# A change to a kernel

A Trainium2 kernel in raw Bass. Each change is traced through the code before it is run; then its result is given, and at the end why.

## The inputs

From the reference program:

~~~python
D_MODEL = 1024
BATCH = 1
SEQ = 2048
DEPTH = 2
CTX_LEN = 256
GRID_W = 64
EPS = 1e-6
N_DIR = 2
W_BRANCH = D_MODEL // 4
D_MIX = 4 * W_BRANCH
ML_HEADS = 4
ML_DH = W_BRANCH // ML_HEADS
ML_CHUNK = 128
DA_HEADS = 4
DA_V = W_BRANCH // DA_HEADS
DA_QK = DA_V // 2
Q_BLOCK = 128
ROPE_BASE = 10000.0
ROPE_AXIS = DA_QK // 2
SSM_HEADS = 4
SSM_P = W_BRANCH // SSM_HEADS
SSM_D_INNER = SSM_HEADS * SSM_P
SSM_GROUPS = 2
SSM_N = 128
SSM_CONV = 3
SSM_CHUNK = 128
SSM_XBC = SSM_D_INNER + 2 * SSM_GROUPS * SSM_N
HG_HEADS = 4
HG_DK = W_BRANCH // HG_HEADS
HG_DV = W_BRANCH // HG_HEADS
HG_CHUNK = 16
D_IN = sum(n for _, n in SEGMENTS)
kernel_name = "hybrid_mlstm_diffattn_ssd_hgrn2_prefix_dit"
F32 = jnp.float32
~~~

The reference program's inputs, by name, type and shape:

~~~text
x: float32 [1, 2048, 1024]
c: float32 [1, 1024]
ctx: float32 [1, 256, 1024]
c_ctx: float32 [1024]
w_mod: float32 [2, 1024, 3072]
b_mod: float32 [2, 3072]
norm_g: float32 [2, 1024]
w_in: float32 [2, 1024, 4632]
w_out: float32 [2, 1024, 1024]
ml_gate_b: float32 [2, 2, 2, 4]
ml_norm_g: float32 [2, 256]
da_lambda: float32 [2, 4, 32]
da_norm_g: float32 [2, 64]
ss_conv_w: float32 [2, 3, 768]
ss_conv_b: float32 [2, 768]
ss_dt_bias: float32 [2, 2, 4]
ss_a_log: float32 [2, 2, 4]
ss_d: float32 [2, 4]
ss_norm_g: float32 [2, 256]
hg_lower: float32 [2, 2, 256]
hg_norm_g: float32 [2, 256]
final_g: float32 [1024]
~~~

## The kernel

This version passes the check below. Parts that the changes do not touch are left out, as marked.

~~~python
from contextlib import ExitStack
import math
import numpy as np
import concourse.bass as bass
from concourse import mybir
F32 = mybir.dt.float32
BF16 = mybir.dt.bfloat16
ALU = mybir.AluOpType
ACT = mybir.ActivationFunctionType
AX = mybir.AxisListType
P = 128
D = 1024
SEQ = 2048
CTX = 256
DEPTH = 2
KT = D // P
CT = CTX // P
NT = (SEQ + CTX) // P
# ... lines 19 to 110 left out
class Kernel:
    def __init__(self, nc, ins, out, preset=()):
        self.preset = preset; self.nc, self.x, self.out, self.tag = nc, ins, out, "all"
        a = {name: nc.dram_tensor(name, shape, F32, kind="ExternalInput" if name in preset else "Internal").ap()
# ... lines 115 to 117 left out
        self.qa, self.qb = [nc.dram_tensor(name, (NT, P, 2 * H * P), BF16, kind="Internal").ap() for name in ("qa", "qb")]
# ... lines 119 to 129 left out
def modulation(k):
    nc = k.nc
    with ExitStack() as c:
        w = [k.sb(c, f"wm{b}", [P, KT, 512]) for b in range(2)]
        cc = k.sb(c, "cc", [P, 2, KT])
        t0 = k.sb(c, "t0", [P, 2, KT])
# ... lines 136 to 141 left out
        s = k.sems(c, "w_in0 w_in1 w_free small_in mod_mm mod_out act_step dve_step stores_done sigma_e sc_ready lb_e lb_l turns")
        with nc.Block() as block:
            @block.sync
            def _(sp):
# ... lines 146 to 154 left out
                for l in range(DEPTH):
                    wl = k.x["w_mod"][l].rearrange("(k p) n -> p k n", p=P)
                    with sp.Fori(0, 3) as i:
                        for b in range(2):
                            hold(sp, s["w_free"], i * 2 + (l * 6 + b + 1), s["turns"])
                            sp.dma_start(w[b][:], wl[:, :, bass.ds((i * 2 + b) * 512, 512)]).then_inc(s[f"w_in{b}"], 16)
# ... lines 161 to 172 left out
            def _(act):
                act.preload_act_table_set(TABLES)
                act.wait_ge(s["small_in"], 16 * 8)
                nc.scalar.activation(t0[:], cc[:], ACT.Exp, scale=-1.0).then_inc(s["sigma_e"], 1)
# ... lines 177 to 181 left out
            def _(dve):
# ... lines 183 to 188 left out
                st.then(nc.vector.tensor_scalar(t0[:], t0[:], 1.0, None, ALU.add))
                st.then(nc.vector.reciprocal(t0[:], t0[:]))
                nc.vector.tensor_tensor(sc[:].rearrange("p k a -> p a k"), cc[:], t0[:], ALU.mult).then_inc(s["sc_ready"], 1)
# ... lines 192 to 198 left out
                for l in range(DEPTH):
                    with dve.Fori(0, 3) as i:
                        for b in range(2):
# ... lines 202 to 204 left out
                            o = k.mod[:, l, bass.ds(m0, 4), :]
                            nc.vector.tensor_tensor(o, ps[b][:, 0:8].rearrange("p (m a) -> p m a", a=2),
                                                    bm[:, l, bass.ds(m0, 4)].unsqueeze(2).to_broadcast([P, 4, 2]),
# ... lines 208 to 224 left out
def hold(sp, sem, value, turns):
    sp.wait_ge(sem, value)
    sp.sem_inc(turns, 1)
def layer_input(k, l):
    if l == 0:
        return (k.x["ctx"][0].rearrange("(t p) n -> t p n", p=P), k.x["x"][0].rearrange("(t p) n -> t p n", p=P))
    return k.stream[0:CT], k.stream[CT:NT]
def projection(k, l):
# ... lines 233 to 239 left out
    order = sorted(gated)
    with ExitStack() as c:
# ... lines 242 to 255 left out
        s = k.sems(c, "w_in x_free small_in g_ready xn_ready xT_mm hT_ready block_mm act_step dve_step "
                      "exp_done e_free copied gated_done lf_neg lf_log lf_key kk_ready lf_neg2 lf_log2 lf_done "
                      + " ".join(f"bank_free{b}" for b in range(RING)) + " " + " ".join(f"st{n}" for n in range(10))
                      + " st_row0 st_row1 st_dt st_kk turns")
        own = list(s.values())
        s.update(k.queue_sems)
        def rounds(eng):
            for kind, first, n in ((1, 0, 1), (0, 1, (NT - CT) // 2)):
                with eng.Fori(0, n) as i:
                    yield i + first, kind, i * 2
        with nc.Block() as block:
            @block.gpsimd
            def _(gp):
# ... lines 269 to 271 left out
                for r, kind, i in rounds(gp):
                    for b in range(2):
                        gp.wait_ge(s["x_free"], r * 2 + (b + 1))
                        gp.dma_start(xt[b][:], (xc_ if kind else xl)[i + b]).then_inc(s[f"x_in{b}"], 16)
            @block.sync
            def _(sp):
# ... lines 278 to 287 left out
                for r, kind, i in rounds(sp):
                    for b in range(2):
                        t = r * 2 + b
                        for n, (c0, w) in enumerate(BLOCKS):
                            if plain[n] and n != 8:
                                hold(sp, s["copied"], r * 18 + (b * 9 + sum(bool(plain[m]) for m in range(n + 1))), s["turns"])
                            if n in gated:
                                hold(sp, s["gated_done"], r * 10 + (b * 5 + order.index(n) + 1), s["turns"])
                            if n == 8:
                                hold(sp, s["lf_done"], r * 2 + (b + 1), s["turns"])
                                hold(sp, s["kk_ready"], r * 2 + (b + 1), s["turns"])
# ... lines 299 to 313 left out
            def _(pe):
# ... lines 315 to 332 left out
                for r, kind, i in rounds(pe):
# ... lines 334 to 344 left out
            def _(act):
# ... lines 346 to 349 left out
                for r, kind, i in rounds(act):
# ... lines 351 to 402 left out
            def _(dve):
# ... lines 404 to 409 left out
                def modulate(r, b, kind):
                    dve.wait_ge(s["xT_mm"], r * 2 + (b + 1))
                    dve.sem_inc(s["x_free"], 1)
                    for q in range(KT):
                        ins = nc.vector.tensor_scalar(hT[b][:, q], ps[5 + q // 4][:, (q % 4) * P:(q % 4 + 1) * P],
                                                      G[:, q, kind:kind + 1], k.mod[:, l, q, kind:kind + 1],
                                                      ALU.mult, ALU.add)
                    ins.then_inc(s["hT_ready"], 1)
                for r, kind, i in rounds(dve):
                    modulate(r, 0, kind)
                    for b in range(2):
                        for n in range(10):
                            c0, w = BLOCKS[n]
                            if n == 5 and b == 0:
                                modulate(r, 1, kind)
# ... lines 425 to 468 left out
        self.place, self.per = {}, {}
# ... lines 470 to 492 left out
def gates(k, l):
    nc = k.nc
    with ExitStack() as c:
# ... lines 496 to 500 left out
        t0 = k.sb(c, "t0", [P, NT, 16])
# ... lines 502 to 509 left out
        R = k.sb(c, "R", [H, 2, 2, NT, P])
# ... lines 511 to 516 left out
        s = k.sems(c, "loaded raw_done e_done gate_done row_mm row_copied m_done mt_mm mt_copied end_mm end_copied "
                      "sum_mm arg_ready out_ready stored dve_step act_step gp_ready a_ready")
        col = lambda n: GT[:, :, GC[n]:GC[n] + 8]
        jobs = [(kind, d, q) for kind in range(2) for d in range(2) for q in range((NT + 3) // 4)]
        with nc.Block() as block:
            @block.sync
            def _(sp):
# ... lines 524 to 533 left out
                for d in range(2):
                    sp.dma_start(k.gr[:, 0, 4 * d:4 * d + 4].rearrange("t h p -> h t p"), NM[:, d]).then_inc(s["stored"], 16)
                    sp.dma_start(k.gr[:, 1, 4 * d:4 * d + 4].rearrange("t h p -> h t p"), R[:, 0, d]).then_inc(s["stored"], 16)
                sp.wait_ge(s["out_ready"], 1)
                sp.dma_start(k.gt.rearrange("t p n -> p t n"), GT[:]).then_inc(s["stored"], 16)
                sp.wait_ge(s["stored"], 16 * 5)
# ... lines 540 to 543 left out
            def _(dve):
# ... lines 545 to 547 left out
                for d in range(2):
                    h = slice(4 * d, 4 * d + 4)
                    V.tensor_tensor(li[:, :, h], gi[:, :, h], gb[:, d, 0].unsqueeze(1).to_broadcast([P, NT, H]), ALU.add)
                    V.tensor_tensor(t0[:, :, h], gi[:, :, 8 + 4 * d:12 + 4 * d],
                                    gb[:, d, 1].unsqueeze(1).to_broadcast([P, NT, H]), ALU.add)
                st.then(V.tensor_tensor(t0[:, :, 8:16], gd[:], dtb[:].unsqueeze(1).to_broadcast([P, NT, 8]), ALU.add))
                V.scalar_tensor_tensor(t1[:], t0[:], -1.0, t0[:], ALU.mult, ALU.min).then_inc(s["raw_done"], 1)
                dve.wait_ge(s["e_done"], 1)
                st.then(V.scalar_tensor_tensor(col("lf"), t0[:, :, 0:8], 0.0, t2[:], ALU.min, ALU.subtract))
# ... lines 557 to 562 left out
                st.then(V.scalar_tensor_tensor(col("dt"), t0[:, :, 8:16], 0.0, t2[:], ALU.max, ALU.add))
# ... lines 564 to 568 left out
                st.then(V.tensor_tensor_scan(f(M[:, 1, 0:CT])[:, ::-1], f(R[:, 1, 1, 0:CT])[:, ::-1],
                                             f(R[:, 0, 1, 0:CT])[:, ::-1], 0.0, ALU.add, ALU.max))
                st.then(V.tensor_tensor_scan(f(M[:, 1, CT:NT])[:, ::-1], f(R[:, 1, 1, CT:NT])[:, ::-1],
                                             f(R[:, 0, 1, CT:NT])[:, ::-1], M[:, 1, 0, 0:1], ALU.add, ALU.max))
# ... lines 573 to 579 left out
                st.then(V.tensor_copy(ms[:, CT:NT - 1, 4:8], me[:, CT + 1:NT, 4:8]))
# ... lines 581 to 595 left out
                V.tensor_tensor(col("ws"), col("ws"), col("dt"), ALU.mult).then_inc(s["out_ready"], 1)
            @block.scalar
            def _(act):
# ... lines 599 to 607 left out
                for n, (kind, d, q) in enumerate(jobs):
                    act.wait_ge(s["row_mm"], n + 1)
                    w = min(4, NT - 4 * q) * P
                    A(R[:, kind, d, 4 * q:4 * q + w // P].rearrange("h t p -> h (t p)"), ps[n % 4][0:H, 0:w], ACT.Copy) \
# ... lines 612 to 630 left out
            def _(pe):
# ... lines 632 to 634 left out
                for n, (kind, d, q) in enumerate(jobs):
                    if n >= 4:
                        pe.wait_ge(s["row_copied"], n - 3)
                    src = GT[:, :, GC["lf"]:GC["lf"] + 8] if kind else li[:]
# ... lines 639 to 661 left out
def tile_rounds(eng, backward):
    for first, n, base in ((0, 1, 0), (CT, (NT - CT) // 2, CT)):
        with eng.Fori(0, n) as i:
            for b in range(2):
                number = i * 2 + (first + b)
                yield number, (i * -2 + (base + 2 * n - 1 - b) if backward else number), b
# ... lines 668 to 740 left out
def states(k, l):
    nc = k.nc
    NLOAD = 9
    with ExitStack() as c:
# ... lines 745 to 755 left out
        S = [k.sb(c, f"S{b}", [P, STW]) for b in range(2)]
# ... lines 757 to 759 left out
        s = k.sems(c, "consts_in memsets zero_rows in0 in1 tile_done dve_step conv_gp conv_sum conv_exp conv_done "
                      "st_exp st_weighted st_stored0 st_stored1 xc_stored turns new_state act_step pe_step")
# ... lines 762 to 764 left out
        with nc.Block() as block:
            @block.sync
            def _(sp):
# ... lines 768 to 774 left out
                for slot, row in () if "xbc" in k.preset else ((1, 0), (CT, P + 1), (CT + 1, 0), (NT, P + 1)):
                    sp.dma_start(k.xbc[slot, row:row + 1], zero[:]).then_inc(s["zero_rows"], 16)
                sp.wait_ge(s["zero_rows"], 64) if "xbc" not in k.preset else None
                for n, t, b in tile_rounds(sp, True):
                    hold(sp, s["tile_done"], n * ENG + ENG, s["turns"])
# ... lines 780 to 868 left out
def mixing(k, l):
# ... lines 870 to 877 left out
    with ExitStack() as c:
# ... lines 879 to 887 left out
        S = two("S", [P, STW])
# ... lines 889 to 925 left out
        s = k.sems(c, "consts_in memsets in0 in1 tile_done dve_step act_step gp_step turns st_exp st_weighted "
# ... lines 927 to 938 left out
        with nc.Block() as block:
            @block.sync
            def _(sp):
# ... lines 942 to 945 left out
                for n, t, b in tile_rounds(sp, False):
                    hold(sp, s["tile_done"], n * ENG + ENG, s["turns"])
# ... lines 948 to 1294 left out
QG = 4
# ... lines 1296 to 1298 left out
def attention_keys(k, l, c, KA, KB, va):
    nc = k.nc
    ENG = 3
    with ExitStack() as c2:
# ... lines 1303 to 1315 left out
        s = k.sems(c2, "memsets in0 in1 v_in tile_done dve_step rotated high rest_ready mid low turn_mm qa_ready "
                       "k_copied qa_stored qb_stored turns act_step")
        NLOAD = 2
        with nc.Block() as block:
            @block.sync
            def _(sp):
# ... lines 1322 to 1326 left out
                for n, t, b in tile_rounds(sp, False):
                    hold(sp, s["tile_done"], n * ENG + ENG, s["turns"])
# ... lines 1329 to 1333 left out
            def _(gp):
                gp.memset(va[:, :, :, DH:DH + 1], 1.0)
                gp.memset(sQB[:, :, 2:4], 0.0)
                gp.memset(sKB[:, :, 2:4], 0.0).then_inc(s["turns"], 1)
                gp.wait_ge(s["turns"], 1)
                gp.memset(sKB[:, :, 2, 0:3], 1.0).then_inc(s["memsets"], 1)
            @block.vector
            def _(dve):
# ... lines 1342 to 1345 left out
                for n, t, b in tile_rounds(dve, False):
# ... lines 1347 to 1364 left out
                    for a, dst in ((0, KA), (1, KB)):
                        dve.wait_ge(s["turn_mm"], n * 3 + (a + 1))
                        V.tensor_copy(dst[:, :, bass.ds(t * P, P)],
# ... lines 1368 to 1373 left out
            def _(act):
                act.preload_act_table_set(TABLES)
                A = nc.scalar.activation
                act.sem_inc(s["qa_stored"], 16)
                act.sem_inc(s["qb_stored"], 16)
                act.wait_ge(s["memsets"], 1)
                for n, t, b in tile_rounds(act, False):
                    act.wait_ge(s["tile_done"], n * ENG + 2 * ENG)
                    act.wait_ge(s["rotated"], n + 1)
                    act.wait_ge(s["qb_stored"], n * 16 + 16)
                    rf = rot[:].rearrange("p a h x f -> p a h (x f)")
                    twice = lambda a: a.unsqueeze(2).to_broadcast([P, HM, 2, DQ])
                    A(sQA[:, :, 0:2], twice(rf[:, 0]), ACT.Copy)
                    A(sQA[:, :, 3], rf[:, 0], ACT.Copy)
                    A(sKA[:, :, 0:4:2], twice(rf[:, 1]), ACT.Copy)
                    A(sKB[:, :, 0], rf[:, 1], ACT.Copy).then_inc(s["high"], 1)
                    act.wait_ge(s["rest_ready"], n + 1)
                    A(sQA[:, :, 2], r1[:, 0], ACT.Copy)
                    A(sQB[:, :, 1], r1[:, 0], ACT.Copy)
                    A(sKA[:, :, 1], r1[:, 1], ACT.Copy)
                    A(sKB[:, :, 1], r1[:, 1], ACT.Copy).then_inc(s["mid"], 1)
                    act.wait_ge(s["low"], n + 1)
                    act.dma_start(k.qb[t], sQB[:].rearrange("p h a n -> p (h a n)")).then_inc(s["qb_stored"], 16)
                    act.wait_ge(s["turn_mm"], n * 3 + 3)
                    act.wait_ge(s["qa_stored"], n * 16 + 16)
                    A(oQA[:], k.bank[2][:].bitcast(BF16), ACT.Copy).then_inc(s["qa_ready"], 1)
                    act.wait_ge(s["qa_ready"], n + 1)
                    act.dma_start(k.qa[t], oQA[:]).then_inc(s["qa_stored"], 16)
                    act.sem_inc(s["tile_done"], 1)
                act.wait_ge(s["qa_stored"], 16 * (NT + 1))
                act.wait_ge(s["qb_stored"], 16 * (NT + 1))
            @block.tensor
            def _(pe):
                for n, t, b in tile_rounds(pe, False):
                    pe.wait_ge(s["tile_done"], n * ENG + 2 * ENG)
                    pe.wait_ge(s["low"], n + 1)
                    for a, src in enumerate((sKA, sKB, sQA)):
                        for h in range(HM):
                            ins = nc.tensor.transpose(k.bank[a][:].bitcast(BF16)[:, h * P:(h + 1) * P],
                                                      src[:, h].rearrange("p a n -> p (a n)"), idb[:])
                        ins.then_inc(s["turn_mm"], 1)
                    pe.wait_ge(s["turn_mm"], n * 3 + 3)
                    pe.sem_inc(s["tile_done"], 1)
        k.clear(s.values())
def attention(k, l):
    nc = k.nc
    lam_init = 0.8 - 0.6 * math.exp(-0.3 * l)
    scale = DQ ** -0.5
    with ExitStack() as c:
        KA = k.sb(c, "KA", [P, HM, NT * P], BF16)
        KB = k.sb(c, "KB", [P, HM, NT * P], BF16)
        va = k.sb(c, "va", [P, NT, H, DH + 1])
        attention_keys(k, l, c, KA, KB, va)
        k.tag += "m"
        two = lambda name, shape, dt=F32: [k.sb(c, f"{name}{b}", shape, dt) for b in range(2)]
        QA = two("QA", [P, QG, HM * P], BF16)
        QB = two("QB", [P, QG, HM * P], BF16)
        QT = two("QT", [P, QG * P], BF16)
        PT = [k.sb(c, f"PT{b}", [P, QG * P]) for b in range(3)]
        mxp = two("mxp", [P, QG, 3])
        mneg = two("mneg", [P, QG])
        mr = two("mr", [P, QG])
        rd = k.sb(c, "rd", [P, QG])
        om = two("om", [P, QG, DH])
        o = k.sb(c, "o", [P, QG, 256])
        sq = k.sb(c, "sq", [P, QG, 256])
        z = two("z", [P, QG, 256])
        ssq = k.sb(c, "ssq", [P, QG * H])
        gr = k.sb(c, "gr", [P, DH])
        lv = k.sb(c, "lv", [P, 4, DQ])
        lm = k.sb(c, "lm", [P, 4])
        eps = k.sb(c, "eps", [P, 1])
        idb = k.sb(c, "idb", [P, P], BF16)
        s = k.sems(c, "consts_in memsets in0 in1 dve_step act_step turns lam_dot lam_exp mx_mm mx_read qb_ready qt_mm "
                      "qt_copied st_mm exp_done pv_mm pv_read gp_step ssq_ready rstd_ready out_ready stored group_done ready")
        LAT = (QG, list(range(NT)), [(0, 1024), (1024, 2048), (2048, NT * P)])
        CTXG = (CT, list(range(CT)), [(0, CTX)])
        per = lambda shape: {"mx": HM * shape[0] * len(shape[2]), "hm": HM, "kt": HM * len(shape[1]), "one": 1}
        base = per(CTXG) if l == 0 else {"mx": 0, "hm": 0, "kt": 0, "one": 0}
        zero = {"mx": 0, "hm": 0, "kt": 0, "one": 0}
        NLOAD = 3
        def groups(eng):
            if l == 0:
                yield CTXG, (lambda kind, i: i), 0, 0, 0, 0
            with eng.Fori(0, (NT - CT) // (2 * QG)) as i:
                for b in range(2):
                    yield (LAT, (lambda kind, j: (i * 2) * per(LAT)[kind] + (b * per(LAT)[kind] + base[kind] + j)),
                           b, i + (1 if l == 0 and b == 0 else 0), i * (2 * QG) + (CT + b * QG), i * 2 + (b + base["one"]))
        with nc.Block() as block:
            @block.sync
            def _(sp):
                for out_, in_ in ((gr[:], k.x["da_norm_g"][l].unsqueeze(0).to_broadcast([P, DH])),
                                  (lv[:].rearrange("p a n -> p (a n)"),
                                   k.x["da_lambda"][l].rearrange("a n -> (a n)").unsqueeze(0).to_broadcast([P, 4 * DQ]))):
                    sp.dma_start(out_, in_).then_inc(s["consts_in"], 16)
                sp.sem_inc(s["group_done"], 2)
                for (nq, kts, units), cnt, b, r, t0, g in groups(sp):
                    hold(sp, s["group_done"], g + 1, s["turns"])
                    ts = bass.ds(t0, nq)
                    sp.dma_start(QA[b][:, 0:nq], k.qa[ts].rearrange("t p n -> p t n")).then_inc(s[f"in{b}"], 16)
# ... lines 1474 to 1482 stand in the diff
                st = Steps(gp, s["gp_step"])
                gp.memset(eps[:], EPS).then_inc(s["memsets"], 1)
                gp.wait_ge(s["ready"], 1)
                for (nq, kts, units), cnt, b, r, t0, g in groups(gp):
                    of = lambda a: a[:, 0:nq].rearrange("p q (h w) -> p (q h) w", h=H)
                    gp.wait_ge(s[f"in{b}"], r * (16 * NLOAD) + 16 * NLOAD)
                    st.then(V.tensor_tensor(of(z[b]), of(z[b]), gr[:].unsqueeze(1).to_broadcast([P, nq * H, DH]),
                                            ALU.mult))
                    gp.wait_ge(s["rstd_ready"], cnt("one", 1))
                    st.then(V.tensor_tensor(of(o), of(o), ssq[:, 0:nq * H].unsqueeze(2).to_broadcast([P, nq * H, DH]),
                                            ALU.mult))
                    V.tensor_tensor(o[:, 0:nq], o[:, 0:nq], z[b][:, 0:nq], ALU.mult).then_inc(s["out_ready"], 1)
                    gp.wait_ge(s["out_ready"], cnt("one", 1))
                    gp.sem_inc(s["group_done"], 1)
                    st.clear()
            @block.vector
            def _(dve):
                V = nc.vector
                st = Steps(dve, s["dve_step"])
                dve.sem_inc(s["stored"], 16)
                dve.wait_ge(s["consts_in"], 32)
                dve.wait_ge(s["memsets"], 1)
                st.then(V.tensor_tensor(lv[:, 0:4:2], lv[:, 0:4:2], lv[:, 1:4:2], ALU.mult))
                V.tensor_reduce(lm[:, 0:2], lv[:, 0:4:2], AX.X, ALU.add).then_inc(s["lam_dot"], 1)
                dve.wait_ge(s["lam_exp"], 1)
                st.then(V.tensor_tensor(lm[:, 2:3], lm[:, 1:2], lm[:, 0:1], ALU.subtract))
                st.then(V.tensor_scalar(lm[:, 3:4], lm[:, 2:3], lam_init, None, ALU.subtract))
                st.then(V.tensor_scalar(gr[:], gr[:], 1.0 - lam_init, None, ALU.mult))
                V.tensor_copy(idb[:], k.ident[:]).then_inc(s["ready"], 1)
                st.clear()
                for (nq, kts, units), cnt, b, r, t0, g in groups(dve):
                    U = len(units)
                    def maxima(hm):
                        p = hm % 2
                        for j in range(nq * U):
                            q, un = j // U, j % U
                            lo, hi = units[un]
                            dve.wait_ge(s["mx_mm"], cnt("mx", hm * nq * U + j + 1))
                            pair = (hm * nq * U + j) % 2
                            ins = V.tensor_reduce(mxp[p][:, q, un:un + 1],
                                                  k.psum[:, 1024 * pair:1024 * pair + hi - lo], AX.X, ALU.max)
                            ins.then_inc(s["mx_read"], 1)
                        dve.wait_ge(s["mx_read"], cnt("mx", (hm + 1) * nq * U))
                        st.then(V.tensor_reduce(mneg[p][:, 0:nq], mxp[p][:, 0:nq, 0:U], AX.X, ALU.max, negate=True))
                        if hm == 0:
                            dve.wait_ge(s[f"in{b}"], r * (16 * NLOAD) + 16 * NLOAD)
                        part = lambda i: QB[b][:, 0:nq, hm * P + 2 * DQ + i]
                        st.then(V.tensor_copy(part(0), mneg[p][:, 0:nq]))
                        st.then(V.tensor_tensor(mr[p][:, 0:nq], mneg[p][:, 0:nq], part(0), ALU.subtract))
                        st.then(V.tensor_copy(part(1), mr[p][:, 0:nq]))
                        V.tensor_tensor(part(2), mr[p][:, 0:nq], part(1), ALU.subtract).then_inc(s["qb_ready"], 1)
                    def outputs(hm):
                        h, m = hm // 2, hm % 2
                        dve.wait_ge(s["pv_mm"], cnt("kt", (hm + 1) * len(kts)))
                        acc = k.bank[6][:, 0:nq * 65].rearrange("p (q w) -> p q w", q=nq)
                        st.then(V.reciprocal(rd[:, 0:nq], acc[:, :, DH]))
                        if m:
                            st.then(V.tensor_scalar(rd[:, 0:nq], rd[:, 0:nq], lm[:, 3:4], None, ALU.mult))
                        elif h == 0:
                            dve.wait_ge(s["stored"], cnt("one", 1) * 16)
                        out_ = om[0] if m else om[1]
                        st.then(V.tensor_tensor(out_[:, 0:nq], acc[:, :, 0:DH],
                                                rd[:, 0:nq].unsqueeze(2).to_broadcast([P, nq, DH]), ALU.mult))
                        dve.sem_inc(s["pv_read"], 1)
                        if m:
                            st.then(V.tensor_tensor(o[:, 0:nq, h * DH:(h + 1) * DH], om[0][:, 0:nq], om[1][:, 0:nq], ALU.add))
                    maxima(0)
                    of = lambda a: a[:, 0:nq].rearrange("p q (h w) -> p (q h) w", h=H)
                    for hm in range(HM):
                        if hm + 1 < HM:
                            maxima(hm + 1)
                        outputs(hm)
                    st.then(V.tensor_tensor(sq[:, 0:nq], o[:, 0:nq], o[:, 0:nq], ALU.mult))
                    V.tensor_reduce(ssq[:, 0:nq * H], sq[:, 0:nq].rearrange("p q (h w) -> p (q h) w", h=H), AX.X, ALU.add) \
                        .then_inc(s["ssq_ready"], 1)
                    st.clear()
            @block.scalar
            def _(act):
                act.preload_act_table_set(TABLES)
                A = nc.scalar.activation
                act.wait_ge(s["lam_dot"], 1)
                A(lm[:, 0:2], lm[:, 0:2], ACT.Exp).then_inc(s["lam_exp"], 1)
                st = Steps(act, s["act_step"])
                act.wait_ge(s["memsets"], 1)
                for (nq, kts, units), cnt, b, r, t0, g in groups(act):
                    w = nq * P
                    NK = len(kts)
                    def turned(hm):
                        act.wait_ge(s["qt_mm"], cnt("hm", hm + 1))
                        A(QT[hm % 2][:, 0:w], k.bank[7][:].bitcast(BF16)[:, 0:w], ACT.Copy).then_inc(s["qt_copied"], 1)
                    turned(0)
                    for hm in range(HM):
                        for i in range(NK):
                            j = hm * NK + i
                            if i == NK - 1 and hm + 1 < HM:
                                turned(hm + 1)
                            act.wait_ge(s["st_mm"], cnt("kt", j + 1))
                            A(PT[j % 3][:, 0:w], k.bank[4 + j % 2][:, 0:w], ACT.Exp, scale=scale) \
                                .then_inc(s["exp_done"], 1)
# ... lines 1582 to 1588 stand in the diff
                pe.wait_ge(s["ready"], 1)
                for (nq, kts, units), cnt, b, r, t0, g in groups(pe):
                    w = nq * P
                    U = len(units)
                    NK = len(kts)
                    first = []
                    def unit(hm, j):
                        q, (lo, hi) = j // U, units[j % U]
                        x = hm * nq * U + j
                        if x >= 2:
                            pe.wait_ge(s["mx_read"], cnt("mx", x - 1))
                        for a in range(lo, hi, 512):
                            e = min(a + 512, hi)
                            ins = T(k.psum[:, 1024 * (x % 2) + a - lo:1024 * (x % 2) + e - lo],
                                    QA[b][:, q, hm * P:(hm + 1) * P], KA[:, hm, a:e], start=True, stop=True)
                        ins.then_inc(s["mx_mm"], 1)
                    def turn(hm):
                        pe.wait_ge(s["qb_ready"], cnt("hm", hm + 1))
                        if hm:
                            pe.wait_ge(s["qt_copied"], cnt("hm", hm))
                        for q in range(nq):
                            ins = nc.tensor.transpose(k.bank[7][:].bitcast(BF16)[:, q * P:(q + 1) * P],
                                                      QB[b][:, q, hm * P:(hm + 1) * P], idb[:])
                        ins.then_inc(s["qt_mm"], 1)
                    def scores(hm, i):
                        j = hm * NK + i
                        if i == 0:
                            pe.wait_ge(s["qt_copied"], cnt("hm", hm + 1))
                        kt = kts[i]
                        T(k.bank[4 + j % 2][:, 0:w], KA[:, hm, kt * P:(kt + 1) * P],
                          QA[b][:, 0:nq, hm * P:(hm + 1) * P], start=True, stop=False)
                        T(k.bank[4 + j % 2][:, 0:w], KB[:, hm, kt * P:(kt + 1) * P], QT[hm % 2][:, 0:w],
                          start=False, stop=True).then_inc(s["st_mm"], 1)
                    def values(j):
                        hm, i = j // NK, j % NK
                        pe.wait_ge(s["exp_done"], cnt("kt", j + 1))
                        if i == 0 and hm:
                            pe.wait_ge(s["pv_read"], cnt("hm", hm))
                        for q in range(nq):
                            ins = T(k.bank[6][:, q * 65:(q + 1) * 65], PT[j % 3][:, q * P:(q + 1) * P],
                                    va[:, kts[i], hm // 2], start=(i == 0 and q == 0), stop=(i == NK - 1),
                                    skip_group_check=True)
                        ins.then_inc(s["pv_mm"], 1)
                    pe.wait_ge(s[f"in{b}"], r * (16 * NLOAD) + 16 * NLOAD)
                    for j in range(nq * U):
                        unit(0, j)
                    turn(0)
                    for hm in range(HM):
                        todo = list(range(nq * U)) if hm + 1 < HM else []
                        for i in range(NK):
                            if i == NK - 1 and hm + 1 < HM:
                                for j in todo:
                                    unit(hm + 1, j)
                                todo = []
                                turn(hm + 1)
                            scores(hm, i)
                            if todo:
                                unit(hm + 1, todo.pop(0))
                            j = hm * NK + i
                            if j >= 1:
                                values(j - 1)
                    values(HM * NK - 1)
        k.clear(s.values())
def output(k, l):
    nc = k.nc
    last = l == DEPTH - 1
    ENG = 3
    with ExitStack() as c:
        two = lambda name, shape: [k.sb(c, f"{name}{b}", shape) for b in range(2)]
        W = k.sb(c, "W", [P, KT, D])
        y = two("y", [P, D])
        x = two("x", [P, D])
        yT = two("yT", [P, KT, P])
        o = two("o", [P, D])
        gate = k.sb(c, "gate", [P, 2, D])
        fg = k.sb(c, "fg", [P, D])
        eps = k.sb(c, "eps", [P, 1])
        sm = k.sb(c, "sm", [P, 4])
        s = k.sems(c, "consts_in in0 in1 tile_done turn_mm turn_copied out_mm summed normed stored0 stored1 turns "
                      "act_step dve_step memsets")
        xc_, xl = layer_input(k, l)
        loops = (((0, 1, 1),) if not last else ()) + ((CT if not last else 0, (NT - CT) // 2, 0),)
        def rounds(eng):
            for first, n, kind in loops:
                with eng.Fori(0, n) as i:
                    for b in range(2):
                        yield i * 2 + (first + b), b, i * 2 + ((0 if kind else CT) + b), i * 2 + b, kind
        with nc.Block() as block:
            @block.sync
            def _(sp):
# ... lines 1679 to 1685 left out
                for n, b, t, ti, kind in rounds(sp):
                    hold(sp, s["tile_done"], n * ENG + ENG, s["turns"])
                    sp.dma_start(y[b][:], k.y[t]).then_inc(s[f"in{b}"], 16)
                    sp.dma_start(x[b][:], (xc_ if kind else xl)[ti]).then_inc(s[f"in{b}"], 16)
# ... lines 1690 to 1693 left out
            def _(pe):
                pe.wait_ge(s["consts_in"], 64)
                for n, b, t, ti, kind in rounds(pe):
# ... lines 1697 to 1711 left out
            def _(dve):
# ... lines 1713 to 1715 left out
                for n, b, t, ti, kind in rounds(dve):
                    dve.wait_ge(s["tile_done"], n * ENG + 2 * ENG)
                    dve.wait_ge(s[f"in{b}"], per_buffer(n, b, 2))
                    dve.wait_ge(s[f"stored{b}"], per_buffer(n, b, 1))
                    for a in range(2):
                        dve.wait_ge(s["out_mm"], n * 2 + (a + 1))
                        sl = slice(a * 512, (a + 1) * 512)
                        st.then(V.tensor_tensor(o[b][:, sl], k.bank[2 + a][:], gate[:, kind, sl], ALU.mult))
# ... lines 1724 to 1733 left out
            def _(act):
# ... lines 1735 to 1737 left out
                for b in range(2):
                    act.sem_inc(s[f"stored{b}"], 16)
                act.wait_ge(s["memsets"], 1)
                for n, b, t, ti, kind in rounds(act):
# ... lines 1742 to 1748 left out
                    if last:
# ... lines 1750 to 1753 left out
                        act.dma_start(k.out[0].rearrange("(t p) n -> t p n", p=P)[ti], o[b][:]) \
                            .then_inc(s[f"stored{b}"], 16)
                    else:
                        act.dma_start(k.stream[t], o[b][:]).then_inc(s[f"stored{b}"], 16)
                    act.sem_inc(s["tile_done"], 1)
                    st.clear() if last else None
                for b in range(2):
                    act.wait_ge(s[f"stored{b}"], 16 * ((NT - CT * last) // 2 + 1))
# ... lines 1762 to 1791 left out
def kernel(**inputs):
# ... lines 1793 to 1796 left out
    for name, a in [(n, np.ascontiguousarray(inputs[n])) for n in IN_NAMES] + list(dram_constants().items()):
        arrays[f"in_{name}"] = a
        ins[name] = nc.dram_tensor(f"in_{name}", a.shape, mybir.dt.from_np(a.dtype), kind="ExternalInput").ap()
    out = nc.dram_tensor("out", (1, SEQ, D), F32, kind="ExternalOutput").ap()
# ... lines 1801 to 1803 left out
~~~

## The check

Each version is built for the chip and then run in the instruction-level simulator with its race detector on. The run must end, and the outputs must be finite and agree with the reference within bounds. A version can fail by a data race, a semaphore race, a deadlock, NaN or inf, wrong values, a read of memory that it has not written, or a refusal by the build. The simulator fills memory that was never written with NaN and refuses most reads of bytes that still belong to an earlier tile. The race detector takes semaphore waits and drains, with what follows from them, as order. Queue order serves between TensorE's matmuls and transposes, except in the row-tile case below; on another engine it does not order a compute instruction's write after an earlier compute instruction's read, whatever the distance. It also counts as data races, when nothing orders them, two engines on one PSUM bank and 32-partition quadrant, reads included; two matmuls from different row tiles of one tiling mode into one bank and quadrant; and two Pool instructions in which different Q7 cores both read or both write the same 16 partitions, the cores being counted from each operand's start partition. A wait on an engine's compute instruction covers its earlier compute instructions. Most reads of SBUF or PSUM bytes last written under another tensor's name are refused, padding included.

## Change 1, to the kernel above

~~~diff
--- before.py
+++ after.py
@@ -1474,9 +1474,6 @@
                     sp.dma_start(QB[b][:, 0:nq], k.qb[ts].rearrange("t p n -> p t n")).then_inc(s[f"in{b}"], 16)
                     sp.dma_start(z[b][:, 0:nq], k.u[ts, :, OFF["da_z"]:OFF["da_z"] + 256].rearrange("t p n -> p t n")) \
                         .then_inc(s[f"in{b}"], 16)
-                    hold(sp, s["out_ready"], cnt("one", 1), s["turns"])
-                    sp.dma_start(k.y[ts, :, 256:512].rearrange("t p n -> p t n"), o[:, 0:nq]).then_inc(s["stored"], 16)
-                sp.wait_ge(s["stored"], 16 * ((NT - CT) // QG + base["one"] + 1))
             @block.gpsimd
             def _(gp):
                 V = nc.gpsimd
@@ -1582,7 +1579,11 @@
                     act.wait_ge(s["ssq_ready"], cnt("one", 1))
                     st.then(A(ssq[:, 0:nq * H], ssq[:, 0:nq * H], ACT.Ln, scale=1.0 / DH, bias=eps[:]))
                     A(ssq[:, 0:nq * H], ssq[:, 0:nq * H], ACT.Exp, scale=-0.5).then_inc(s["rstd_ready"], 1)
+                    act.wait_ge(s["out_ready"], cnt("one", 1))
+                    act.dma_start(k.y[bass.ds(t0, nq), :, 256:512].rearrange("t p n -> p t n"), o[:, 0:nq]) \
+                        .then_inc(s["stored"], 16)
                     st.clear()
+                act.wait_ge(s["stored"], 16 * ((NT - CT) // QG + base["one"] + 1))
             @block.tensor
             def _(pe):
                 T = nc.tensor.matmul
~~~

### Trace

1. Hunk 1, sync queue of `attention`: removes the per-group hold on `out_ready`, the store of `o[:, 0:nq]` to `k.y[ts, :, 256:512]` that increments `stored`, and the closing wait on `stored`. Hunk 2, scalar queue: adds at each group's end a wait on `out_ready` at `cnt("one", 1)`, the same store with the same increment, and after the loop the wait on `stored`. No tile, bank or shape changes.

2. Is the moved store legal and ordered after its data? The source `o` is SBUF, the destination DRAM, and the Activation queue may issue plain DMAs by the Trainium skill's DMA page. `o` is last written by `V.tensor_tensor(o[:, 0:nq], ...).then_inc(s["out_ready"], 1)` on Pool, and the store waits for that count. In group 0 `cnt("one", 1)` is 1; in the first latent group of layer 0 it is 0 + base 1 + 1 = 2. This closes.

3. Can `o` be overwritten while the store reads it? The vector queue runs `dve.wait_ge(s["stored"], cnt("one", 1) * 16)` at h = 0, m = 0, before writing `o`. `stored` starts with 16, so group 0 passes and group 1 needs 32, which only group 0's store supplies. The end wait in layer 0 is 16 * (16 // 4 + 1 + 1) = 96: five stores plus the seed. In layer 1 it is 80: four plus the seed. Both counts agree.

4. Can the scalar queue block a cycle? Its new wait needs Pool's `out_ready`, and Pool needs `rstd_ready`, which the scalar queue increments just before. Pool also needs `in{b}`, supplied by sync. Sync waits only on `group_done`, from Pool. No cycle appears.

5. What went away with the removed hold on the sync queue? Before, sync issued group g's three loads, held until `out_ready` of group g, and only then reached the loads of g+1. Pool's `out_ready` follows all work on the group's data. Now only `hold(sp, s["group_done"], g + 1, s["turns"])` stands before the loads.

6. Does `group_done` alone protect the buffers? It is seeded by `sp.sem_inc(s["group_done"], 2)`, and Pool adds one per finished group. Loading group g therefore needs g-1 finished groups, which makes group g-2 safe. That suits strictly alternating buffers.

7. Do the buffers alternate? For layer 0, `groups` first yields `CTXG, ..., 0, 0, 0, 0`: b = 0, r = 0, t0 = 0, g = 0. The loop's first trip with i = 0, b = 0 yields b = 0, r = 1, t0 = 2, g = 0 + (0 + 1) = 1. Groups 0 and 1 share buffer 0. Group 2 has b = 1, group 3 b = 0, group 4 b = 1.

8. First trips by hand in layer 0. Group 0: `group_done` 2 >= 1, and three DMAs write `QA[0][:, 0:2]`, `QB[0][:, 0:2]` and `z[0][:, 0:2]`. Group 1: `group_done` 2 >= 2 passes from the seed alone, and three DMAs write `QA[0][:, 0:4]`, `QB[0][:, 0:4]` and `z[0][:, 0:4]`. Nothing between them waits on `in0` or on any reader of group 0. The Trainium skill's DMA page says DMAs through the same engine or queue are not ordered, and only a completion semaphore orders them. So the second `QA[0]` write overlaps the first write and also TensorE's reads `QA[b][:, q, ...]` for group 0. `QB[0]` is further written by the vector engine in `part(0)` to `part(2)`, and `z[0]` by Pool, unordered with the second load.

9. Does the increment count suffer too? All six loads increment `in0`; consumers of group 0 wait for 0 * 48 + 48 = 48. That value can be reached by a mixture of both groups' increments, so the wait is ambiguous. This is a second fault, from the same lost wait.

10. Later trips. Group 2 needs 3, so group 0 is done, and it uses buffer 1. Group 3 needs 4, so groups 0 and 1 are done and buffer 0 is free. Group 4, the last, needs 5, so group 2 is done and buffer 1 is free. Layer 1 starts with g = 0 at b = 0 and g = 1 at b = 1, alternating. Only the pair 0 and 1 of layer 0 breaks.

11. Weighing: the unordered overlap in buffer 0 occurs on every schedule, since the seed admits group 1 at once. The overlapping DMA writes arise as soon as the second group's loads are issued, plausibly before the `in0` wait is settled. The semaphore ambiguity is the close second; wrong values would only follow later. The forecast is a data race on `QA[0]`, `QB[0]` or `z[0]` in layer 0.

Verdict before the run: it fails with a data race (chance of passing: 4 in 100).

### Result

The version failed with a data race.

~~~text
RaceCondition: Single-core race (core 0)
WRITE(attention0m_QA0) without proper synchronization with prior op WRITE(attention0m_QA0) that updates attention0m_in0 to 16, but this WRITE only waited on attention0m_in0 >= 0 since its last clear or decrement (304 increments before that are not counted). Both are SDMA packets (numbered per (queue, engine) ring, over the whole run, in the order their producers registered them): prior is packets on HWDGE queue of SP (qSPDynamicHW) engines 0,1,2,3,4,5,6,7,8,9,10,11,12,13,14,15 (#680 on engine 0); current is packets on HWDGE queue of SP (qSPDynamicHW) engines 0,1,2,3,4,5,6,7,8,9,10,11,12,13,14, [cut]
Prior Instruction I-7326 :  SP DMACopy out=[dt.bfloat16@attention0m_QA0_set:[[4096, 128], [1024, 2], [1, 1024]]] in=[dt.bfloat16@qa_set:[[1024, 128], [131072, 2], [1, 1024]]] queue=qSPDynamicHW mode=Copy oob_is_err=True cce_op=AluOpType.bypass single_packet=False ant_dge_precooked=True  update:S[attention0m_in0]+=16
Current Instruction I-7348 :  SP DMACopy out=[dt.bfloat16@attention0m_QA0_set:[[4096, 128], [1024, 4], [1, 1024]], R64[SP_bcreg0_lo:SP_bcreg0_hi]] in=[dt.bfloat16@qa_set:R[SP_tmp_7346][[1024, 128], [131072, 4], [1, 1024]], R64[SP_bcreg0_lo:SP_bcreg0_hi]] queue=qSPDynamicHW mode=Copy oob_is_err=True cce_op=AluOpType.bypass single_packet=False ant_dge_precooked=True  update:S[attention0m_in0]+=16
~~~

## Trying a fix

Step 8 found it: prior I-7326 (count 2, `in0` to 16) is group 0's `QA0` load; current I-7348 (count 4, waited `in0` >= 0) is group 1's. Current's engine list is cut. Repair: alternating buffers, as `group_done` assumes, with `CTXG` on buffer 1 and its round offset moved.

~~~diff
--- before.py
+++ after.py
@@ -1455,9 +1455,9 @@
         def groups(eng):
             if l == 0:
-                yield CTXG, (lambda kind, i: i), 0, 0, 0, 0
+                yield CTXG, (lambda kind, i: i), 1, 0, 0, 0
             with eng.Fori(0, (NT - CT) // (2 * QG)) as i:
                 for b in range(2):
                     yield (LAT, (lambda kind, j: (i * 2) * per(LAT)[kind] + (b * per(LAT)[kind] + base[kind] + j)),
-                           b, i + (1 if l == 0 and b == 0 else 0), i * (2 * QG) + (CT + b * QG), i * 2 + (b + base["one"]))
+                           b, i + (1 if l == 0 and b == 1 else 0), i * (2 * QG) + (CT + b * QG), i * 2 + (b + base["one"]))
         with nc.Block() as block:
             @block.sync
~~~

Layer 0 now uses buffers 1, 0, 1, 0, 1, so each reload follows the group two before it. Waits become 48, 96, 144 on `in1` and 48, 96 on `in0`. New risk: adjacent groups overlap. The next `qb_ready` follows the vector reads of bank 6, `qb_ready` for the last head map covers the maxima reads, and `stored` still guards `o` and `ssq`. A hidden ordering fault remains possible, but a pass is likely. Chance of passing: 88 in 100.

The patched version passed the check.

The run confirms that the renumbered buffers remove the race and that no other fault stops layer 0 or 1; the two changed lines were not tested apart, and the patched version was not run on a chip. The patch cures the fault and gives up neither the moved store nor the two groups in flight. Seeding `group_done` with 1 would also order the loads, but would lose that overlap in both layers.

## Why change 1 failed

A seed of 2 on `group_done` makes group g-2 safe, so it protects a buffer only if no two consecutive groups share it. This follows from `hold(sp, s["group_done"], g + 1, s["turns"])`. Before the change, the hold on `out_ready` kept sync from the next loads until the current group's data had been used, so the shared buffer did no harm.

The hazard is real on a chip: the Trainium skill's DMA page says that queue order does not order two DMAs' writes, and the second load can also overwrite group 0's data before its readers run.

The trace in hindsight. Steps 7 and 8 decided it, and the result confirms the write-write pair. Step 9's mixed `in0` count was also real by the code, though the run stopped at the race; the patched version lacks it, since the two groups use different semaphores. Step 10's "Only the pair 0 and 1 of layer 0 breaks" agrees with the `group_done` counts, and the totals 96 and 80 in step 3 recount correctly.

To carry over. When a wait leaves a load queue, check whether it was also spacing the loads, and compare the number of groups in flight that the remaining waits permit with the buffers of every run of that many consecutive groups (here every pair), including any group yielded before the loop.
